# A change to a kernel

A Trainium2 kernel in Tile. Each change is traced through the code before it is run; then its result is given, and at the end why.

## The inputs

From the reference program:

~~~python
D_MODEL = 1024
BATCH = 1
SEQ = 1024
DEPTH = 2
DEC_BATCH = 8
DEC_SEQ = 1
PAST_LEN = 8192
PAGE_SIZE = 128
N_MIXERS = 2
N_LRU = (DEPTH + 1) // 2
N_CMOD = DEPTH // 2
D_RNN = D_MODEL
N_RG_BLOCKS = 4
RG_BLOCK = D_RNN // N_RG_BLOCKS
RG_C = 8.0
LRU_CONV = 4
D_CONV = D_MODEL
CMOD_CONV = 31
D_FF = 3 * D_MODEL
FFN_CONV = 3
N_MEM = 256
XA_HEADS = 4
XA_HEAD_DIM = D_MODEL // XA_HEADS
EPS = 1e-6
kernel_name = "hybrid_rglru_conformer_convffn_step"
_first_inputs = setup_inputs
_narrow_inputs = setup_inputs
~~~

The reference program's inputs, by name, type and shape:

~~~text
x_prompt: float32 [1, 1024, 1024]
x_sample: float32 [8, 1, 1024]
state_lru_h: float32 [1, 8, 1024]
state_lru_conv: float32 [1, 8, 3, 1024]
state_cmod_conv: float32 [1, 8, 30, 1024]
state_ffn_conv: float32 [2, 8, 2, 3072]
cache_mem_k: float32 [2, 8, 256, 4, 256]
cache_mem_v: float32 [2, 8, 256, 4, 256]
mem_prompt: float32 [1, 256, 1024]
norm_mix: float32 [2, 1024]
norm_xa: float32 [2, 1024]
norm_ffn: float32 [2, 1024]
norm_final: float32 [1024]
lru_w_in: float32 [1, 1024, 2048]
lru_conv_w: float32 [1, 4, 1024]
lru_conv_b: float32 [1, 1024]
lru_wa: float32 [1, 4, 256, 256]
lru_ba: float32 [1, 1024]
lru_wx: float32 [1, 4, 256, 256]
lru_bx: float32 [1, 1024]
lru_lambda: float32 [1, 1024]
lru_w_out: float32 [1, 1024, 1024]
cm_w_pw1: float32 [1, 1024, 2048]
cm_b_pw1: float32 [1, 2048]
cm_dw_w: float32 [1, 31, 1024]
cm_dw_b: float32 [1, 1024]
cm_ln_g: float32 [1, 1024]
cm_ln_b: float32 [1, 1024]
cm_w_pw2: float32 [1, 1024, 1024]
mem_norm: float32 [2, 1024]
xa_w_q: float32 [2, 1024, 1024]
xa_w_kv: float32 [2, 1024, 2048]
xa_w_o: float32 [2, 1024, 1024]
ffn_w_up: float32 [2, 1024, 6144]
ffn_conv_w: float32 [2, 3, 3072]
ffn_conv_b: float32 [2, 3072]
ffn_w_down: float32 [2, 3072, 1024]
~~~

## The kernel

This version passes the check below. Parts that the changes do not touch are left out, as marked.

~~~python
from contextlib import ExitStack
import concourse.bass as bass
import concourse.tile as tile
from concourse import mybir
from concourse.masks import make_identity
from concourse._compat import with_exitstack
F32 = mybir.dt.float32
F32R = mybir.dt.float32r
AF = mybir.ActivationFunctionType
ALU = mybir.AluOpType
AX = mybir.AxisListType
PSUM = bass.MemoryType.PSUM
P = 128
D = 1024
KD = 8
NP = 1024
NS = 8
T = NP + NS
CH = 344
NCH = 3
NMEM = 256
# ... lines 22 to 24 left out
ISQ = HD ** -0.5
PASSES = ((0, 0), (0, 1), (1, 0))
GS = 4
NVT = 4
JS = tuple(range(8))
JP = (4, 5, 6, 7)
DW = (6, 3)
SKEW = 1
# ... lines 33 to 38 stand in the diff
NPART = 3
LOOK = 2
RAHEAD = 1
@with_exitstack
def hybrid_step(
    ctx: ExitStack,
    tc: tile.TileContext,
    x_cols, mem_cols, cols_m, cols_a, cols_b, cols_f, cols_c, taps_,
    state_lru_conv, state_cmod_conv, state_ffn_conv, cache_mem_k, cache_mem_v,
    w_kv, w_in, w_gate, w_lout, w_q, w_o, w_up, w_down, w_pw1, w_pw2,
    y_cols, o_lru_h_p, o_lru_conv_p, o_cm_p, o_ffn_p, o_mem_k, o_mem_v,
    o_lru_h_s, o_lru_conv_s, o_cm_s, o_ffn_s,
):
    nc = tc.nc
    ctx.enter_context(tc.manual_schedule())
    V, S, G, PE = nc.vector, nc.scalar, nc.gpsimd, nc.tensor
    cp = ctx.enter_context(tc.tile_pool(name="cp", bufs=1))
    sp = ctx.enter_context(tc.tile_pool(name="sp", bufs=NSLOT))
    wp = ctx.enter_context(tc.tile_pool(name="wp", bufs=1))
# ... lines 58 to 62 left out
        return f"{s}_{uid[0]}"
    def const(shape, name):
        return cp.tile(shape, F32, tag=name, name=name)
    def dram(shape, name):
        return dp.tile(shape, F32, tag=name, name=name)
    def slot(name, shape=None, dt=F32):
        return sp.tile(shape or [P, T], dt, tag="s", name=nm(name))
    def small(name, shape, big=False):
# ... lines 71 to 77 stand in the diff
    def act(out, in_, func=AF.Copy, **kw):
        return S.activation(out=out, in_=in_, func=func, **kw)
    def tt(e, out, a, b, op):
        return e.tensor_tensor(out=out, in0=a, in1=b, op=op)
    def stt(out, a, sc, b, op0=ALU.mult, op1=ALU.add, **kw):
        return V.scalar_tensor_tensor(out=out, in0=a, scalar=sc, in1=b, op0=op0, op1=op1, **kw)
    def bc(ap, axis, shape):
        return ap.unsqueeze(axis).to_broadcast(shape)
    def f32(ap):
        return ap.bitcast(F32)
    ident = const([P, P], "ident")
    make_identity(nc, ident)
    diag = const([P, 32], "diag")
    V.tensor_reduce(out=diag, in_=ident.rearrange("p (t c) -> p c t", t=4), axis=AX.X, op=ALU.add)
    zero = const([P, 32], "zero")
    G.memset(zero, 0.0)
    ones = const([P, P], "ones")
    G.memset(ones, 1.0)
    ones_mean = const([P, P], "ones_mean")
    G.memset(ones_mean, 1.0 / D)
    eps_t = const([P, 1], "eps_t")
    G.memset(eps_t, EPS)
    def part_tiles(name, shape=None):
        return (slot(name + "h", shape, F32R), slot(name + "l", shape, F32R))
    def split(parts, src, scale=None):
        h, l = parts
        if scale is None:
            act(h, src)
            tt(V, l, src, f32(h), ALU.subtract)
        else:
            act(h, src, scale=scale)
            stt(l, src, scale, f32(h), ALU.mult, ALU.subtract)
    def parts_of(name, src, e=None):
        h, l = part_tiles(name, list(src.shape))
        act(h, src)
        tt(e or V, l, src, f32(h), ALU.subtract)
        return (h, l)
    order = []
    def w_cols(key, src, nk=KD, n=P):
        order.append((key, [P, nk, n], src))
    def w_kvs(l):
        for cc in range(4):
            for kp in range(4):
                w_cols(("kv", l, cc, kp), w_kv[l, kp, cc], 2, 512)
# ... lines 122 to 124 left out
    for o in LRU_ORDER:
        i = int(o[1])
        if o[0] == "g":
            order.append((("gates", i), [P, 2, 2, 256], w_gate[i]))
# ... lines 129 to 136 left out
    def w_ffn(l):
        for gi in range(24 // GS):
            for t in range(gi * GS, gi * GS + GS):
                w_cols(("up", l, t), w_up[l, 0, t])
                w_cols(("up", l, 24 + t), w_up[l, 0, 24 + t])
            for m2 in range(4):
                w_cols(("dn", l, gi, m2), w_down[l, gi, m2], GS, 256)
# ... lines 144 to 155 left out
    def load_raw(n):
        while wstate["raw"] < min(n, len(order)):
            key, shape, src = order[wstate["raw"]]
            t = wp.tile(shape, F32, tag="w", name=nm("w"), bufs=NRAW)
            nc.sync.dma_start(out=t, in_=src)
            wraw.append(t)
            wstate["raw"] += 1
    def prep(n):
        while wstate["made"] < min(wstate["cur"] + n, len(order)):
            i = wstate["made"]
            load_raw(i + 1 + RAHEAD)
            h = wp.tile(order[i][1], F32R, tag="wh", name=nm("wh"), bufs=NPART)
            l = wp.tile(order[i][1], F32R, tag="wl", name=nm("wl"), bufs=NPART)
            act(h, wraw[i])
            wmade.append((h, l))
            wstate["made"] += 1
        prep_low(n)
    def prep_low(n):
        while wstate["low"] < min(wstate["made"], wstate["cur"] + max(n - wstate["skew"], 1)):
            i = wstate["low"]
            h, l = wmade[i]
            tt(wstate["eng"], l, wraw[i], f32(h), ALU.subtract)
            wraw[i] = None
            wstate["low"] += 1
    def getw(key, look=LOOK):
        i = wstate["cur"]
        assert order[i][0] == key, (order[i][0], key)
        prep(1 + look)
        wstate["cur"] += 1
        return wmade[i]
    bg = []
# ... lines 187 to 200 stand in the diff
        mms(ps, w, xs, range(len(xs)), range(NCH), hooks)
    def table(name, src, rows):
        t = const([P, KD, sum(n for _, n in rows)], name)
        off, r = {}, 0
        for key, n in rows:
            off[key] = r
            r += n
        return t, off, lambda: G.dma_start(out=t, in_=src)
    colM = const([P, KD, 2], "colM")
    colA, offA, load_a = table("colA", cols_a, _ROWS_A)
    colB, offB, load_b = table("colB", cols_b, _ROWS_B)
    def ca(key, m, i=0, n=1):
        return colA[:, m, offA[key] + i:offA[key] + i + n]
    def cb_(key, m, i=0, n=1):
        return colB[:, m, offB[key] + i:offB[key] + i + n]
    def load_mem(mem, t):
        mem.append(slot("mem", [P, 4, NMEM]))
        nc.sync.dma_start(out=mem[t], in_=mem_cols[t])
    S.dma_start(out=colM, in_=cols_m)
    mem = []
    load_mem(mem, 0)
    load_raw(1)
    load_mem(mem, 1)
    load_raw(NRAW)
    load_a()
    xt = []
    def x_load():
        t = slot("x")
        nc.sync.dma_start(out=t, in_=x_cols[len(xt)])
        xt.append(t)
    mrs = const([P, 2], "mrs")
    def mem_stats():
# ... lines 233 to 235 left out
        tt(V, sq[0], sq[0], sq[1], ALU.add)
        acc = slot("macc", [P, NMEM])
        V.tensor_reduce(out=acc, in_=sq[0].rearrange("p k t -> p t k"), axis=AX.X, op=ALU.add)
        def rest():
            a = aux()
            for t in range(2):
                PE.matmul(a[:, t:t + 1], acc[:, t * P:(t + 1) * P], ones_mean[:, 0:1], start=True, stop=True)
            act(mrs, a[:, 0:2], AF.Sqrt, bias=eps_t)
            V.reciprocal(out=mrs, in_=mrs)
        return rest
    kvd = [dram([NH, P, D], f"kvd{l}") for l in range(2)]
    class KV:
        pass
    def kv_start(l, mem):
        kv = KV()
        kv.l = l
        kv.memg = []
        kv.t = {}
        def half(hf):
            kv.memg.append(part_tiles("memg", [P, 4, NMEM]))
            for m in range(4):
                split([q[:, m, :] for q in kv.memg[hf]], mem[hf][:, m, :], colM[:, 4 * hf + m, l:l + 1])
        half(0)
        prep(1)
        half(1)
        return kv
    def kv_cols(kv, cc, hooks=()):
        ps = mmt()
        if cc % 2 == 0:
            kv.t[cc // 2] = [slot("kvtok", [P, D]) for _ in range(2)]
        for kp in range(4):
            w = getw(("kv", kv.l, cc, kp))
            for k in (2 * kp, 2 * kp + 1):
                for t in range(2):
                    for n, (wi, xi) in enumerate(PASSES):
                        PE.matmul(ps[:, t, :], kv.memg[k // 4][xi][:, k % 4, t * P:(t + 1) * P], w[wi][:, k % 2, :],
                                  start=(k == 0 and n == 0), stop=(k == KD - 1 and n == len(PASSES) - 1))
            if kp < len(hooks):
                hooks[kp]()
        dst = kv.t[cc // 2]
        for t in range(2):
            act(dst[t][:, (cc % 2) * 512:(cc % 2 + 1) * 512], ps[:, t, :], scale=mrs[:, t:t + 1])
        if cc % 2 == 1:
            o = (o_mem_k if cc < 2 else o_mem_v)[kv.l, 0].rearrange("m h d -> m (h d)")
            for t in range(2):
                G.dma_start(out=o[t * P:(t + 1) * P, :], in_=dst[t])
                if cc == 3:
                    G.dma_start(out=kvd[kv.l][:, :, 512 + t * 256:512 + (t + 1) * 256].rearrange("h p c -> p h c"),
                                in_=dst[t].rearrange("p (h c) -> p h c", h=NH))
    def kv_kt(kv):
        kts = {}
        def unit(hf, m):
            if m == 0:
                kts[hf] = slot("KT", [P, 4, NMEM])
            a = aux()
            for d in range(2):
                for t in range(2):
                    c0 = (hf * 4 + m + d) * P
                    PE.transpose(a[:, d * 256 + t * P:d * 256 + (t + 1) * P], kv.t[0][t][:, c0:c0 + P], ident)
            V.tensor_copy(kts[hf][:, m:m + 2, :], a.rearrange("p (d t) -> p d t", d=2))
            if m == 2:
                G.dma_start(out=kvd[kv.l][2 * hf:2 * hf + 2, :, 0:512].rearrange("h p c -> p h c"),
                            in_=kts[hf].rearrange("p (h d) m -> p h (d m)", h=2))
        return [lambda hf=hf, m=m: unit(hf, m) for hf in range(2) for m in (0, 2)]
# ... lines 300 to 304 left out
    def norm_tile(st, m, xm, g):
        if m == 0:
            st["acc"] = slot("acc")
            act(st["acc"], xm, AF.Square)
        else:
            q = slot("sq")
            act(q, xm, AF.Square)
            tt(G, st["acc"], st["acc"], q, ALU.add)
        if g is None:
            return None
        parts = part_tiles("xg")
# ... lines 316 to 363 stand in the diff
                held[1](held[0], r.t)
            fin(ps, r.t)
            pump(2 if i < len(todo) - 1 else 0)
        return r.t
    xd = [x_cols] + [dram([KD, P, T], f"xd{i}") for i in range(1, 5)]
    def spill(i, m, xm):
        S.dma_start(out=xd[i][m], in_=xm)
# ... lines 371 to 374 left out
    st = {}
    xg = []
    def x_tile(m):
        xg.append(norm_tile(st, m, xt[m], ca("mix", m, 0)))
    ms = []
    kv_cols(kv0, 0, [lambda: (x_load(), ms.append(mem_stats())), x_load, lambda: (x_load(), ms[0]())])
    kv_cols(kv0, 1, [lambda: (x_tile(0), x_load(), x_load()), lambda: (x_tile(1), x_load()),
                     lambda: (x_tile(2), x_load()), x_load])
    load_b()
    kt = kv_kt(kv0)
    kv_cols(kv0, 2, [lambda: x_tile(3), lambda: (x_tile(4), kt[0]()), lambda: (x_tile(5), kt[1]()),
                     lambda: (x_tile(6), kt[2]())])
    kv_cols(kv0, 3, [lambda: (x_tile(7), kt[3]())])
    c8 = const([P, 2, KD], "c8")
    lam = colA[:, :, offA["lam"]]
    sc_ = const([P, 6, KD], "sc_")
    act(sc_[:, 0, :], lam, AF.Abs)
    act(sc_[:, 1, :], sc_[:, 0, :], AF.Exp, scale=-1.0)
    V.tensor_scalar(out=sc_[:, 2, :], in0=sc_[:, 1, :], scalar1=1.0, scalar2=None, op0=ALU.add)
    act(sc_[:, 3, :], sc_[:, 2, :], AF.Ln)
    V.tensor_scalar(out=sc_[:, 4, :], in0=sc_[:, 2, :], scalar1=-1.0, scalar2=None, op0=ALU.add)
    tt(V, sc_[:, 4, :], sc_[:, 1, :], sc_[:, 4, :], ALU.subtract)
    V.reciprocal(out=sc_[:, 5, :], in_=sc_[:, 2, :])
    tt(V, sc_[:, 4, :], sc_[:, 4, :], sc_[:, 5, :], ALU.mult)
    tt(V, sc_[:, 3, :], sc_[:, 3, :], sc_[:, 4, :], ALU.add)
    V.tensor_scalar(out=sc_[:, 5, :], in0=lam, scalar1=-1.0, scalar2=0.0, op0=ALU.mult, op1=ALU.max)
    tt(V, sc_[:, 3, :], sc_[:, 3, :], sc_[:, 5, :], ALU.add)
    V.tensor_scalar(out=c8[:, 0, :], in0=sc_[:, 3, :], scalar1=8.0, scalar2=None, op0=ALU.mult)
    V.tensor_scalar(out=c8[:, 1, :], in0=sc_[:, 3, :], scalar1=-8.0, scalar2=None, op0=ALU.mult)
    lru_s = const([P, KD, NS], "lru_s")
    tmp = slot("tmp", [P, KD, NS, 3])
    tt(V, tmp, colA[:, :, offA["stc"]:offA["stc"] + 24].rearrange("p m (b t) -> p m b t", t=3),
       bc(colA[:, :, offA["cw"]:offA["cw"] + 3], 2, [P, KD, NS, 3]), ALU.mult)
    V.tensor_reduce(out=lru_s, in_=tmp, axis=AX.X, op=ALU.add)
# ... lines 409 to 418 left out
        def fin(ps, rstd, mid=None):
# ... lines 420 to 430 left out
    def gate_hooks(b):
        w = getw(("gates", b), look=0)
        hk = {}
# ... lines 434 to 444 left out
    def lru_chain(b):
        js = (2 * b, 2 * b + 1)
        a, a2 = {}, {}
        def one():
            for j in js:
# ... lines 450 to 453 left out
                th = sgm[(0, j)]
# ... lines 455 to 458 left out
        def two():
            for j in js:
                th = sgm[(0, j)]
# ... lines 462 to 477 left out
    def gate_fin(j):
        def fin(ps, rstd, mid=None):
            g = slot("gate")
            tt(V, v3(g), ps[:, :, 0:CH], v3(rstd), ALU.mult)
# ... lines 482 to 484 left out
            def rest():
                tt(V, g, g, yl[j], ALU.mult)
                op[j] = parts_of("op", g)
            late.append(rest)
        return fin
    wstate["skew"] = 1
    rstd = lead(st, [(("r0", xg), rec_fin(0)), (("r1", xg), rec_fin(1))])
    o = [n for n in LRU_ORDER[2:]]
    pieces = []
    while o:
        n = o.pop(0)
        w = getw(n)
        hk, blk = None, None
        if o and o[0][0] == "g":
            blk = int(o.pop(0)[1])
            hk = gate_hooks(blk)
        if len(pieces) == 1:
            hk = hk or {}
            hk.setdefault(0, []).append(pieces.pop(0))
        ps = mmt()
        step(ps, w, xg, hk)
        prep(1 + LOOK)
        def mid():
# ... lines 508 to 510 left out
            if blk is not None:
                pieces.extend(lru_chain(blk))
                pieces.pop(0)()
        (rec_fin if n[0] == "r" else gate_fin)(int(n[1]))(ps, rstd, mid)
    flush()
    def out_proj(key, ops, g, src, dst, done=(), hooks={}, pair=None):
        st = {}
        xg = []
# ... lines 519 to 529 stand in the diff
            else:
                ps = mmt()
                step(ps, getw(key + (m,)), ops, hooks.get(m))
            xm = xs[m]
            tt(V, v3(xm), ps[:, :, 0:CH], v3(xm), ALU.add)
            xg.append(norm_tile(st, m, xm, g(m)))
            spill(dst, m, xm)
            if m + 2 < KD:
                xs.append(reload(src, m + 2))
        return st, xg
    wstate["skew"] = 0
    st, xg = out_proj(("lout",), [op[j] for j in range(8)], lambda m: cb_("xa", m, 0), 0, 1)
    def cols_to_rows(stash, n, name):
        r = slot(name, [n, D])
        for g in range(2):
            a = aux()
            for i in range(4):
                PE.transpose(a[0:n, i * P:(i + 1) * P], stash[:, 4 * g + i, :], ident)
            act(r[:, g * 512:(g + 1) * 512], a[0:n, :])
        return r
    def lru_states():
        r = cols_to_rows(lstash, 20, "lrows")
        G.dma_start(out=o_lru_conv_p[0, 0], in_=r[0:3, :])
        G.dma_start(out=o_lru_conv_s[0, :, 2, :], in_=r[3:11, :])
        G.dma_start(out=o_lru_h_p[0], in_=r[11:12, :])
        G.dma_start(out=o_lru_h_s[0], in_=r[12:20, :])
        G.dma_start(out=o_lru_conv_s[0, :, 0:2, :], in_=state_lru_conv[0, :, 1:3, :])
    pm = const([P, 2, NS, 32], "pm")
    G.memset(pm, 0.0)
    def attention(l, st, xg, g_next, src, dst, hooks=None):
        qd = dram([NS, NH, HD], f"qd{l}")
        od = dram([4, P, NP], f"od{l}")
        q, q8, o = {}, {}, {}
        osm = small("osm", [P, KD, NS])
        class Head:
            def __init__(self, h):
                self.h = h
                self.raw = kv_head(l, h)
                self.mx, self.p, self.PT, self.x2 = {}, {}, {}, {}
            def KVh(self):
                self.kv = part_tiles("kvp", [P, D])
                act(self.kv[0], self.raw)
            def KVl(self):
                tt(V, self.kv[1], self.raw, f32(self.kv[0]), ALU.subtract)
# ... lines 574 to 598 left out
            def T(self, i):
# ... lines 600 to 614 left out
                    o[m] = slot("of", [P, NP]) if spilled else part_tiles("o")
# ... lines 616 to 694 left out
            def X6(self):
                h = self.h
                a = aux()
                for d in range(2):
                    PE.transpose(a[:, d * P:(d + 1) * P], self.os[:, d * P:(d + 1) * P], ident)
                av = a[:, 0:256].rearrange("p (d g r) -> p d g r", d=2, g=4)[:, :, :, 0:2]
                V.tensor_copy(osm[:, 2 * h:2 * h + 2, :].rearrange("p d (r g) -> p d g r", g=4), av)
        def q_fin(m):
            def fin(ps, rstd):
                t = slot("qf")
                tt(V, v3(t), ps[:, :, 0:CH], v3(rstd), ALU.mult)
                q8[m] = small("q8", [P, NS])
                V.tensor_copy(q8[m], t[:, NP:T])
                hi, lo = q[m] = part_tiles("q")
                act(hi, t)
                if m % 2 and m > 1:
                    H[m // 2].KVl()
                tt(V, lo, t, f32(hi), ALU.subtract)
            return fin
        H = {}
        def merge(*ds):
            out = {}
            for d in ds:
                for k, v in d.items():
                    out.setdefault(k, []).extend(v)
            return out
        def hooksA(h):
            f = H[h]
            hk = {2: [lambda: f.S(0)], 3: [lambda: f.S(1)], 4: [lambda: f.N(0), lambda: f.S(2)],
                  5: [lambda: f.N(1), lambda: f.T(0), lambda: f.X2k(0)], 6: [lambda: f.S(3), lambda: f.N(2)],
                  7: [lambda: f.T(1), lambda: f.N(3)]}
            if h >= 1:
                e = H[h - 1]
                hk = merge({2: [e.X3]}, hk, {5: [e.X5a]})
            return hk
        def hooksB(h):
            f = H[h]
            hk = {0: [lambda: H.update({h + 1: Head(h + 1)})], 1: [f.X1, lambda: f.X2q(0)], 2: [lambda: f.T(2)],
                  3: [lambda: f.Vp(0, 0), lambda: f.X2a(4)], 4: [lambda: f.T(3), lambda: f.Vp(1, 0), lambda: f.X2b(0, 0)],
                  5: [lambda: f.Vp(0, 1), lambda: f.X2b(0, 1)],
                  6: [lambda: f.Vp(1, 1), lambda: f.X2b(4, 0), lambda: H[h + 1].KVh()],
                  7: [lambda: f.X2b(4, 1)]}
            if h >= 1:
                e = H[h - 1]
                hk = merge({3: [e.X4]}, hk, {5: [e.X5b], 6: [e.X6]})
            if h == 2:
# ... lines 741 to 747 stand in the diff
            w = getw(("q", l, m), look=LOOK if m < 2 else 0)
            h = m // 2 - 1
            hk = {}
            if h >= 0:
# ... lines 752 to 761 stand in the diff
                q_fin(0)(held, r.t)
            q_fin(m)(ps, r.t)
        f, e = H[3], H[2]
        raws = [slot("oraw") for m in range(4)]
        def o_load(m):
            nc.sync.dma_start(out=raws[m][:, 0:NP], in_=od[m])
        def o_hi(m):
            o[m] = ops[m] = part_tiles("o")
            act(o[m][0][:, 0:NP], raws[m][:, 0:NP])
        def o_lo(m):
            h, lo = o[m]
            tt(V, lo[:, 0:NP], raws[m][:, 0:NP], f32(h)[:, 0:NP], ALU.subtract)
        def run(ps, w, *ks):
            for k in ks:
                mms(ps, w, ops, (k,), (0, 1), first=4, last=7)
        o_load(0)
        o_load(1)
        f.X2k(0)
        ps0 = mmt()
        w0 = getw(("o", l, 0), look=0)
        ops = [o.get(m) for m in range(KD)]
        e.Vp(1, 1)
        run(ps0, w0, 4)
# ... lines 785 to 790 stand in the diff
        o_load(2)
        o_load(3)
        f.X2q(0)
        f.X2a(4)
        f.X5a()
        o_lo(0)
        run(ps0, w0, 5)
# ... lines 798 to 800 left out
        run(ps1, w1, 5)
# ... lines 802 to 807 left out
        run(ps0, w0, 0)
        f.T(0)
        run(ps1, w1, 0)
        f.S(3)
        run(ps0, w0, 1)
        f.N(2, V)
        f.T(1)
        o_hi(3)
        run(ps1, w1, 1)
# ... lines 817 to 820 left out
        run(ps0, w0, 2)
        f.N(3, V)
        f.T(2)
        f.X2b(0, 1)
        f.Vp(1, 0)
        run(ps1, w1, 2)
        f.T(3)
# ... lines 828 to 830 left out
        run(ps0, w0, 3)
        f.Vp(0, 1)
        f.X3()
        run(ps1, w1, 3)
        e.X6()
        f.Vp(1, 1)
        prep(LOOK - 1)
        ops = [o[m] for m in range(KD)]
        run(ps0, w0, 6)
        f.X4()
        run(ps1, w1, 6)
        run(ps0, w0, 7)
# ... lines 843 to 848 stand in the diff
            tt(V, d[1], osm[:, m, :], f32(d[0]), ALU.subtract)
        mms(ps0, w0, ops, range(KD), (2,))
        mms(ps1, w1, ops, range(KD), (2,))
        return out_proj(("o", l), ops, g_next, src, dst, [ps0, ps1], hooks or {})
    fstash = const([P, 24, 10], "fstash")
    ffn_s = const([P, 2, KD, NS, 3], "ffn_s")
    sin = {}
# ... lines 856 to 858 left out
    def ffn_states_in():
        colF = sin["F"]
        for l in range(2):
            prod = slot("prod", [P, KD, NS, 3])
            for t in range(2):
# ... lines 864 to 866 left out
                tt(V, d, s, bc(w, 2, [P, KD, NS, 3]), ALU.mult)
            tt(V, ffn_s[:, l], ffn_s[:, l], prod, ALU.add)
    def ffn(l, st, xg, g_next, src, dst, hooks={}):
        nst, nxg = {}, []
        x = []
        ngrp = 24 // GS
        acts = {}
        cs = {}
        def g_fin(t):
            th, jj = t // KD, t % KD
            def fin(ps, rstd):
                g = slot("g")
                tt(V, v3(g), ps[:, :, 0:CH], v3(rstd), ALU.mult)
                G.tensor_copy(fstash[:, t, :], g[:, NP - 2:T])
                wv = [cb_("fw", jj, l * 9 + tap * 3 + th) for tap in range(3)]
                c = slot("c")
                act(c, g, AF.Identity, scale=wv[2], bias=cb_("fb", jj, l * 3 + th))
                conv_taps(c, g, [(1, wv[1]), (2, wv[0])], NP)
                tt(V, c[:, NP:T], c[:, NP:T], ffn_s[:, l, jj, :, th], ALU.add)
                act(c, c, AF.Gelu_apprx_tanh)
                tt(G, c, c, rstd, ALU.mult)
                cs[t] = c
            return fin
        def u_fin(t):
            def fin(ps, rstd):
# ... lines 892 to 895 left out
        rstd = None
        for gi in range(ngrp):
            todo = []
            for t in range(gi * GS, gi * GS + GS):
                todo += [((("up", l, t), xg), g_fin(t)), ((("up", l, 24 + t), xg), u_fin(t))]
            if gi == 0:
                rstd = lead(st, todo)
                for m in range(KD):
                    x.append(reload(src, m))
            else:
                for (key, xs), fin in todo:
                    ps = mmt()
                    step(ps, getw(key), xs)
                    fin(ps, rstd)
            a = [acts.pop(t) for t in range(gi * GS, gi * GS + GS)]
            if gi == ngrp - 1 and g_next is None:
                last_down(l, a, x)
                return
            for m in range(KD):
                ps = mmt()
                if m % 2 == 0:
                    w = getw(("dn", l, gi, m // 2))
                c0 = (m % 2) * P
                step(ps, [p[:, :, c0:c0 + P] for p in w], a, hooks.get(m) if gi == ngrp - 1 else None)
                tt(V, v3(x[m]), ps[:, :, 0:CH], v3(x[m]), ALU.add)
                if gi == ngrp - 1:
                    nxg.append(norm_tile(nst, m, x[m], g_next(m) if g_next else None))
                    if dst is not None:
                        spill(dst, m, x[m])
        return nst, nxg, x
    def last_down(l, a, x):
        w = []
        prep_low(len(order))
        for m2 in range(4):
            i = wstate["cur"]
            wstate["cur"] += 1
            if i < len(wmade):
                w.append(wmade[i])
                continue
            load_raw(i + 1)
            parts = part_tiles("wd", [P, GS, 256])
            split(parts, wraw[i])
            w.append(parts)
            wmade.append(parts)
            wstate["made"] += 1
            wstate["low"] += 1
        turn = [0]
        def bank():
            turn[0] += 1
            return aux() if turn[0] % 2 else mmt()[:, 0, :]
        def norm(r, n, acc):
            rs = slot("rs", [P, n])
            def stats():
                sm = bank()
                PE.matmul(sm[:, 0:n], ones_mean, acc, start=True, stop=True)
                act(rs, sm[:, 0:n], AF.Sqrt, bias=eps_t)
            def out(m):
                xm = x[m][:, r]
                tt(G if m % 2 else V, xm, xm, rs, ALU.mult)
                (nc.sync, S)[m % 2].dma_start(out=y_cols[m, :, r], in_=xm)
            return [stats, lambda: V.reciprocal(out=rs, in_=rs)] + [lambda m=m: out(m) for m in range(KD)]
        todo = []
        for c in range(NCH):
            r = slice(LAST[c], LAST[c + 1])
            n = LAST[c + 1] - LAST[c]
            acc = slot("acc", [P, n])
            q = None
            for m in range(KD):
                ps = bank()
                for k in range(GS):
                    for i, (wi, xi) in enumerate(PASSES):
                        PE.matmul(ps[:, 0:n], w[m // 2][wi][:, k, (m % 2) * P:(m % 2 + 1) * P], a[k][xi][:, r],
                                  start=(k == 0 and i == 0), stop=(k == GS - 1 and i == len(PASSES) - 1))
                xm = x[m][:, r]
                tt(V, xm, ps[:, 0:n], xm, ALU.add)
                if q is not None:
                    tt(V, acc, acc, q, ALU.add)
                    q = None
                if m == 0:
                    act(acc, xm, AF.Square)
                else:
                    q = slot("sq", [P, n])
                    act(q, xm, AF.Square)
                    if m == KD - 1:
                        tt(V, acc, acc, q, ALU.add)
                act(xm, xm, scale=cb_("fin", m))
                if m >= 1:
                    for _ in range(min(len(todo), 1 if m < 3 else 2)):
                        todo.pop(0)()
                if c == 0 and m == 3:
                    ffn_states_out(l)
            todo += norm(r, n, acc)
        for f in todo:
            f()
    def ffn_states_out(l):
        for th in range(3):
            r = slot("frows", [10, D])
            for g in range(2):
                a = aux()
                for i in range(4):
                    PE.transpose(a[0:10, i * P:(i + 1) * P], fstash[:, th * KD + 4 * g + i, :], ident)
                act(r[:, g * 512:(g + 1) * 512], a[0:10, :])
            G.dma_start(out=o_ffn_p[l, 0, :, th * D:(th + 1) * D], in_=r[0:2, :])
            G.dma_start(out=o_ffn_s[l, :, 1, th * D:(th + 1) * D], in_=r[2:10, :])
        G.dma_start(out=o_ffn_s[l, :, 0, :], in_=state_ffn_conv[l, :, 1, :])
    cm_s = const([P, KD, NS], "cm_s")
    tapc = const([P, KD - NVT, 32], "tapc")
    G.dma_start(out=tapc, in_=taps_[:, NVT:])
    def cm_states_load():
        for hf in range(2):
            sin[hf] = slot("colC", [P, KD, 120])
            nc.sync.dma_start(out=sin[hf], in_=cols_c[hf])
    def cm_states_in(hf):
        colC = sin[hf]
        pc = slot("pc", [P, KD, 4, 30])
        tt(V, pc, colC.rearrange("p m (b t) -> p m b t", t=30),
           bc(colB[:, :, offB["dw"]:offB["dw"] + 30], 2, [P, KD, 4, 30]), ALU.mult)
        V.tensor_reduce(out=cm_s[:, :, hf * 4:(hf + 1) * 4], in_=pc, axis=AX.X, op=ALU.add)
    st, xg = attention(0, st, xg, lambda m: cb_("ffn", m, 0), 1, 2,
                       {2: {0: [ffn_states_load], 4: [lru_states]}, 3: {4: [ffn_states_in]}})
    st, xg, _ = ffn(0, st, xg, lambda m: ca("mix", m, 1), 2, 3,
                    {0: {0: [cm_states_load]}, 1: {3: [lambda: cm_states_in(0)]}, 2: {3: [lambda: cm_states_in(1)]}})
    cstash = const([P, KD, 38], "cstash")
    cc, sgs = {}, {}
# ... lines 1020 to 1022 left out
    def chain(j, g):
        cc[j] = slot("dc")
        def start():
            act(cc[j], g, AF.Identity, scale=cb_("dw", j, 30), bias=cb_("dwb", j))
            tt(V, cc[j][:, NP:T], cc[j][:, NP:T], cm_s[:, j, :], ALU.add)
        dve.append([start] + [lambda s_=s_: conv_taps(cc[j], g, [(s_, cb_("dw", j, 30 - s_))], NP)
# ... lines 1029 to 1037 left out
    def taps_out(j, g):
        nc.sync.dma_start(out=gd[j][:, 0:32], in_=zero)
        nc.sync.dma_start(out=gd[j][:, 32:], in_=g[:, 0:NP])
        sgs[("s", j)] = small("gs", [P, NS])
        V.tensor_copy(sgs[("s", j)], g[:, NP:T])
    def taps_w(j):
        w = tap_w[j] = slot("tw", [P, 32, 32])
        tt(V, w, bc(diag, 1, [P, 32, 32]), bc(tapc[:, j - NVT, :], 2, [P, 32, 32]), ALU.mult)
    def taps_in(j):
        tap_x[j] = []
        for g in range(4):
            tap_x[j].append(slot("tx"))
            b = gd[j][32 * g:32 * g + 32, :]
            src = bass.AP(b.tensor, b.offset + 21, [[1, 4], [32 + NP, 32], [1, T]])
            G.dma_start(out=tap_x[j][g], in_=src)
    def taps(j, c):
        if c == 0:
            cc[j] = slot("dc")
        a = aux()
        for q in range(8):
            lo = max(0, 4 * q - 8) if c == 0 else 0
            s0 = 512 * c + 8 - 4 * q + lo
            for g in range(4):
                PE.matmul(a[32 * g:32 * g + 32, lo:512], tap_w[j][:, 4 * q + g, :],
                          tap_x[j][g][:, s0:s0 + 512 - lo],
                          start=(q == 0), stop=(q == 7), tile_position=(0, 32 * g))
        act(cc[j][:, c * 512:(c + 1) * 512], a, AF.Identity, bias=cb_("dwb", j))
        if c == 1:
            V.tensor_scalar(out=cc[j][:, NP:T], in0=sgs.pop(("s", j)), scalar1=cb_("dw", j, 30),
                            scalar2=cb_("dwb", j), op0=ALU.mult, op1=ALU.add)
            tt(V, cc[j][:, NP:T], cc[j][:, NP:T], cm_s[:, j, :], ALU.add)
    def b_fin(j):
        def fin(ps, rstd):
            sg = sgs[j] = slot("sg")
            tt(V, v3(sg), ps[:, :, 0:CH], v3(rstd), ALU.mult)
            act(sg, sg, AF.Sigmoid, bias=cb_("cmb", j, 1))
            dve_work(DW[0])
        return fin
    def a_fin(j):
        def fin(ps, rstd):
            g = slot("glu")
            tt(V, v3(g), ps[:, :, 0:CH], v3(rstd), ALU.mult)
            stt(g, g, cb_("cmb", j, 0), sgs.pop(j), ALU.add, ALU.mult)
            V.tensor_copy(cstash[:, j, :], g[:, NP - 30:T])
            if j < NVT:
                chain(j, g)
            else:
                taps_out(j, g)
            dve_work(DW[0])
        return fin
    todo = []
    for j in JS:
        todo += [((("pw1", 8 + j), xg), b_fin(j)), ((("pw1", j), xg), a_fin(j))]
# ... lines 1091 to 1112 stand in the diff
        taps(JP[i], 0)
        tick()
        if i + 1 < len(JP):
            taps_in(JP[i + 1])
        taps(JP[i], 1)
        tick()
    prep(3)
    for i in range(len(JP)):
        tap_tile(i)
    adds = [lambda j=j: mean_add(j) for j in JS[:NVT - 1] + JP + JS[NVT - 1:NVT]]
# ... lines 1123 to 1129 left out
    accv, z = {}, []
    def mean_of(c):
        a = aux()
        PE.matmul(a[:, 0:CH], ones_mean, accm[0][:, c * CH:(c + 1) * CH], start=True, stop=True)
        act(mean[:, c * CH:(c + 1) * CH], a[:, 0:CH])
    def centre(i):
        if i < KD:
            tt(V, cc[i], cc[i], mean, ALU.subtract)
        j = i - 1
        if 0 <= j < KD:
            accv[j] = slot("accv")
            act(accv[j], cc[j], AF.Square)
        j = i - 2
# ... lines 1143 to 1167 stand in the diff
    st, xg = attention(1, st, xg, lambda m: cb_("ffn", m, 1), 4, 1)
    ffn(1, st, xg, None, 1, None)
_OUTS = [
    (KD, P, T), (1, 1, D), (1, 1, 3, D), (1, 1, 30, D), (2, 1, 2, 3 * D),
    (2, 1, NMEM, NH, HD), (2, 1, NMEM, NH, HD), (1, NS, D), (1, NS, 3, D), (1, NS, 30, D), (2, NS, 2, 3 * D),
]
_ROWS_A = (("mix", 2), ("cw", 4), ("cb", 1), ("ba", 1), ("bx", 1), ("lam", 1), ("stc", 24), ("sth", 8))
_ROWS_B = (("cmb", 2), ("dw", 31), ("dwb", 1), ("lng", 1), ("lnb", 1), ("xa", 2), ("ffn", 2), ("fin", 1),
           ("fw", 18), ("fb", 6))
def _lay_out(i):
    import numpy as np
    def cols(*rows):
# ... lines 1180 to 1189 left out
    out = dict(
        x_cols=np.concatenate([w["x_prompt"][0], w["x_sample"][:, 0]]).T.reshape(KD, P, T),
        mem_cols=w["mem_prompt"][0].T.reshape(2, 4, P, NMEM).transpose(0, 2, 1, 3),
        cols_m=cols(w["mem_norm"]),
        cols_a=cols(w["norm_mix"], w["lru_conv_w"], w["lru_conv_b"], w["lru_ba"], w["lru_bx"], w["lru_lambda"],
                    w["state_lru_conv"], w["state_lru_h"]),
        cols_b=cols(w["cm_b_pw1"], w["cm_dw_w"], w["cm_dw_b"], w["cm_ln_g"], w["cm_ln_b"], w["norm_xa"],
                    w["norm_ffn"], w["norm_final"], w["ffn_conv_w"], w["ffn_conv_b"]),
        cols_f=cols(w["state_ffn_conv"]),
        cols_c=cols(w["state_cmod_conv"]).reshape(P, KD, 2, 120).transpose(2, 0, 1, 3),
        taps=shifts.reshape(8, 4, KD, 4, 32)[:, ::-1].transpose(1, 4, 2, 0, 3).reshape(P, KD, 32),
        state_lru_conv=w["state_lru_conv"], state_cmod_conv=w["state_cmod_conv"],
        state_ffn_conv=w["state_ffn_conv"], cache_mem_k=w["cache_mem_k"], cache_mem_v=w["cache_mem_v"],
# ... lines 1203 to 1205 left out
        w_up=blocks(w["ffn_w_up"], 8, P), w_down=blocks(w["ffn_w_down"], GS, 256),
# ... lines 1207 to 1212 left out
def kernel(**inputs):
# ... lines 1214 to 1218 left out
    for name, a in _lay_out(inputs).items():
        arrays[f"in_{name}_dram"] = a
        args.append(nc.dram_tensor(f"in_{name}_dram", a.shape, mybir.dt.from_np(a.dtype), kind="ExternalInput").ap())
    for i, shape in enumerate(_OUTS):
        args.append(nc.dram_tensor(f"out_{i}_dram", shape, F32, kind="ExternalOutput").ap())
# ... lines 1224 to 1227 left out
~~~

## The check

Each version is built for the chip and then run in the instruction-level simulator with its race detector on. The run must end, and the outputs must be finite and agree with the reference within bounds. A version can fail by a data race, a semaphore race, a deadlock, NaN or inf, wrong values, a read of memory that it has not written, or a refusal by the build. The simulator fills memory that was never written with NaN and refuses most reads of bytes that still belong to an earlier tile. Tile gives a tile its slot at its first write; tiles of one tag take their slots in the order in which the code first writes them, while other ready work may be reordered; a deadlock over slots is found when the kernel is built.

## Change 1, to the kernel above

~~~diff
--- before.py
+++ after.py
@@ -33,6 +33,9 @@
 GH = (2, 4, 5, 6)
 PK = (5, 4)
 TAIL = 8
+CM = 0
+PQ = 3
+WK = (0, 1, 2)
 LAST = (0, 392, 776, 1032)
 NSLOT = 38
 NRAW = 3
@@ -71,7 +74,13 @@
         return sp.tile(shape, F32, tag="mb" if big else "m", name=nm(name), bufs=3 if big else 10)
     def mmt():
         return pp.tile([P, NCH, 512], F32, tag="mm", name=nm("mm"))
+    spare = []
+    flip = [0]
     def aux():
+        if spare:
+            flip[0] += 1
+            if flip[0] % 2:
+                return spare[flip[0] // 2 % len(spare)]
         return pp.tile([P, 512], F32, tag="aux", name=nm("aux"))
     def v3(t):
         return t.rearrange("p (c t) -> p c t", c=NCH)
@@ -187,14 +196,15 @@
     def pump(n=None):
         for _ in range(len(bg) if n is None else min(n, len(bg))):
             bg.pop(0)()
-    def mms(ps, w, xs, ks, chunks, hooks=None, first=0, last=None):
+    def mms(ps, w, xs, ks, chunks, hooks=None, first=0, last=None, passes=(0, 1, 2)):
         last = len(xs) - 1 if last is None else last
         for k in ks:
-            for n, (wi, xi) in enumerate(PASSES):
+            for n in passes:
+                wi, xi = PASSES[n]
                 for c in chunks:
                     PE.matmul(
                         ps[:, c, 0:CH], w[wi][:, k, :], xs[k][xi][:, c * CH:(c + 1) * CH],
-                        start=(k == first and n == 0), stop=(k == last and n == len(PASSES) - 1))
+                        start=(k == first and n == 0), stop=(k == last and n == passes[-1]))
             for f in (hooks or {}).get(k, ()):
                 f()
     def step(ps, w, xs, hooks=None):
@@ -316,48 +326,28 @@
         split(parts, xm, g)
         return parts
     class Rms:
-        def __init__(self, accs):
+        def __init__(self, *accs):
             self.accs = accs
-        def first(self):
+            self.t = slot("rstd")
+        def part(self, c):
+            cols = slice(c * CH, (c + 1) * CH)
             a = aux()
-            for c in range(9):
-                lo = min(c * P, T - P)
-                for i, acc in enumerate(self.accs):
-                    PE.matmul(a[:, c:c + 1], acc[:, lo:lo + P], ones_mean[:, 0:1],
-                              start=(i == 0), stop=(i == len(self.accs) - 1))
-            r9 = small("r9", [P, 16])
-            act(r9[:, 0:9], a[:, 0:9], AF.Sqrt, bias=eps_t)
-            V.reciprocal(out=r9[:, 0:9], in_=r9[:, 0:9])
-            self.dg = []
-            for g in range(2):
-                dg = slot("dg", [P, 4, P])
-                tt(V, dg, bc(ident, 1, [P, 4, P]), bc(r9[:, 4 * g:4 * g + 4], 2, [P, 4, P]), ALU.mult)
-                self.dg.append(dg.rearrange("p c t -> p (c t)"))
-            dg = small("dg2", [P, NS])
-            V.tensor_scalar(out=dg, in0=ident[:, P - NS:P], scalar1=r9[:, 8:9], scalar2=None, op0=ALU.mult)
-            self.dg.append(dg)
-            self.r9 = r9
-        def second(self):
-            out = slot("rstd")
-            for g in range(3):
-                n = 512 if g < 2 else NS
-                b = aux()
-                PE.matmul(b[:, 0:n], ones, self.dg[g], start=True, stop=True)
-                act(out[:, g * 512:g * 512 + n], b[:, 0:n])
-            self.t = out
-            return out
+            for i, acc in enumerate(self.accs):
+                PE.matmul(a[:, 0:CH], ones_mean, acc[:, cols], start=(i == 0), stop=(i == len(self.accs) - 1))
+            act(self.t[:, cols], a[:, 0:CH], AF.Sqrt, bias=eps_t)
+            V.reciprocal(out=self.t[:, cols], in_=self.t[:, cols])
     def lead(st, todo, hooks={}):
-        r = Rms([st["acc"]])
+        r = Rms(st["acc"])
         held = None
         for i, ((key, xs), fin) in enumerate(todo):
             ps = mmt()
             w = getw(key)
             hk = {k: list(v) for k, v in hooks.get(i, {}).items()}
             if i == 1:
-                hk.setdefault(3, []).insert(0, r.second)
+                for c in range(NCH):
+                    hk.setdefault(WK[c], []).insert(0, lambda c=c: r.part(c))
             step(ps, w, xs, hk)
             if i == 0:
-                r.first()
                 held = (ps, fin)
                 continue
             if i == 1:
@@ -519,11 +509,14 @@
         xs = [reload(src, 0), reload(src, 1)]
         if pair:
             done = [mmt(), mmt()]
-            w = [getw(key + (0,)), getw(key + (1,), look=0)]
+            w = [getw(key + (0,), look=1), getw(key + (1,), look=0)]
             for k in range(KD):
                 pair(k)
-                for m in range(2):
-                    mms(done[m], w[m], ops, [k], range(NCH), last=KD - 1)
+                if k == PQ:
+                    prep(LOOK)
+                for n in ((0, 2), (1,)):
+                    for m in range(2):
+                        mms(done[m], w[m], ops, [k], range(NCH), last=KD - 1 if n == (1,) else KD, passes=n)
         for m in range(KD):
             if m < len(done):
                 ps = done[m]
@@ -741,7 +734,7 @@
                 hk[6].pop(0)
                 hk[5].append(f.X5a)
             return hk
-        r = Rms([st["acc"]])
+        r = Rms(st["acc"])
         held = None
         for m in range(KD):
             ps = mmt()
@@ -752,10 +745,10 @@
                 pk = {PK[m % 2]: [lambda: prep(LOOK)]}
                 hk = merge(hooksA(h), pk) if m % 2 == 0 else merge(pk, hooksB(h))
             if m == 1:
-                hk = {3: [r.second, lambda: H.update({0: Head(0)})], 7: [lambda: H[0].KVh(), lambda: H[0].KVl()]}
+                hk = {3: [lambda: H.update({0: Head(0)})], 7: [lambda: H[0].KVh(), lambda: H[0].KVl()]}
+                hk = merge({WK[c]: [lambda c=c: r.part(c)] for c in range(NCH)}, hk)
             step(ps, w, xg, hk)
             if m == 0:
-                r.first()
                 held = ps
                 continue
             if m == 1:
@@ -785,6 +778,7 @@
         ps1 = mmt()
         w1 = getw(("o", l, 1), look=0)
         run(ps1, w1, 4)
+        spare.extend([ps0[:, 2, :], ps1[:, 2, :]])
         f.X1()
         o_hi(0)
         f.S(0)
@@ -843,6 +837,7 @@
         f.X5b()
         run(ps1, w1, 7)
         f.X6()
+        spare.clear()
         for m in range(KD):
             d = [x_[:, NP:T] for x_ in o[m]]
             V.tensor_copy(d[0], osm[:, m, :])
@@ -1091,22 +1086,22 @@
     mem = []
     kv1 = []
     lead(st, todo, {0: {0: [lambda: (load_mem(mem, 0), load_mem(mem, 1))], 6: [lambda: kv1.append(kv_start(1, mem))]},
-                    1: {2: [lambda: taps_w(JP[0]), lambda: taps_w(JP[1])], 5: [lambda: taps_w(JP[2])],
-                        7: [lambda: taps_w(JP[3])]},
-                    2: {5: [lambda: ffn_states_out(0)]}, 14: {4: [lambda: taps_in(JP[0])]}})
+                    2: {5: [lambda: ffn_states_out(0)]}, 3: {2: [lambda: taps_w(JP[0]), lambda: taps_w(JP[1])]},
+                    4: {2: [lambda: taps_w(JP[2])], 5: [lambda: taps_w(JP[3])]}, 14: {4: [lambda: taps_in(JP[0])]}})
     kv1 = kv1[0]
     def cm_states_out():
         r = cols_to_rows(cstash, 38, "crows")
         G.dma_start(out=o_cm_p[0, 0], in_=r[0:30, :])
         G.dma_start(out=o_cm_s[0, :, 29, :], in_=r[30:38, :])
         G.dma_start(out=o_cm_s[0, :, 0:29, :], in_=state_cmod_conv[0, :, 1:30, :])
-    accm = [None]
+    accm = [None, None]
     def mean_add(j):
         if accm[0] is None:
-            accm[0] = slot("accm")
-            V.tensor_copy(accm[0], cc[j])
-        else:
-            tt(V, accm[0], accm[0], cc[j], ALU.add)
+            accm[0] = cc[j]
+            return
+        m = slot("accm") if accm[1] is None else accm[1]
+        tt(V, m, accm[0], cc[j], ALU.add)
+        accm[0] = accm[1] = m
     def tick():
         dve_work(DW[1])
     def tap_tile(i):
@@ -1143,25 +1138,37 @@
         if 2 <= j < KD:
             tt((G, V)[j % 2], accv[j % 2], accv[j % 2], accv.pop(j), ALU.add)
     def z_step(s):
+        j = s - 2
+        if 0 <= j < KD:
+            tt(V, z[j][1], cc[j], f32(z[j][0]), ALU.subtract)
         if s < KD:
-            tt(V, cc[s], cc[s], r.t, ALU.mult)
+            tt(V, cc[s], cc[s], r[0].t, ALU.mult)
         j = s - 1
         if 0 <= j < KD:
             act(cc[j], cc[j], AF.Silu, scale=cb_("lng", j), bias=cb_("lnb", j))
             z.append(part_tiles("z"))
             act(z[j][0], cc[j])
-        j = s - 2
-        if 0 <= j < KD:
-            tt(V, z[j][1], cc[j], f32(z[j][0]), ALU.subtract)
     tail(TAIL)
     kv_cols(kv1, 0, [lambda: tail(2), lambda: tail(2), lambda: tail(2), lambda: tail(300)])
-    kv_cols(kv1, 1, [lambda: [mean_of(c) for c in range(NCH)], lambda: (centre(0), centre(1)), lambda: (centre(2), centre(3)),
-                     lambda: (centre(4), centre(5))])
-    r = Rms([])
+    def ahead(*fs):
+        def run():
+            prep(1 + LOOK)
+            for f in fs:
+                f()
+        return run
+    def cen(*i):
+        return ahead(*[lambda j=j: centre(j) for j in i])
+    def aft(*i):
+        return lambda: [centre(j) for j in i]
+    CC = (aft, cen)[CM]
+    kv_cols(kv1, 1, [ahead(lambda: [mean_of(c) for c in range(NCH)]), CC(0, 1), CC(2, 3), CC(4, 5)])
+    r = []
+    def rms_start():
+        r.append(Rms(accv[0], accv[1]))
     kt = kv_kt(kv1)
-    kv_cols(kv1, 2, [lambda: (centre(6), centre(7)), lambda: (centre(8), centre(9), kt[0]()),
-                     kt[1], lambda: (r.accs.extend([accv[0], accv[1]]), r.first(), kt[2]())])
-    kv_cols(kv1, 3, [r.second, lambda: (kt[3](), z_step(0)), lambda: z_step(1), lambda: z_step(2)])
+    kv_cols(kv1, 2, [CC(6, 7), CC(8, 9), lambda: (kt[0](), kt[1]()), lambda: (rms_start(), r[0].part(0), r[0].part(1))])
+    kv_cols(kv1, 3, [lambda: (r[0].part(2), kt[2](), kt[3]()), lambda: z_step(0), lambda: z_step(1)])
+    z_step(2)
     z_step(3)
     st, xg = out_proj(("pw2",), z, lambda m: cb_("xa", m, 1), 3, 4, pair=lambda k: z_step(k + 4))
     cm_states_out()
~~~

### Trace

1. The diff, in order.
- Constants `CM = 0`, `PQ = 3`, `WK = (0, 1, 2)`.
- `aux()` may hand out `spare` entries, which are third-bank views of `mm` tiles.
- `mms` gains `passes`; start and stop flags are recomputed.
- `Rms` is rewritten: one `rstd` slot, three `part(c)` calls, each with one `aux` bank and 344 columns. `r9`, `dg` and `dg2` go.
- `lead` and `attention` call `r.part` as hooks of the second tile.
- `out_proj`'s pair branch: first `getw` with `look=1`, `prep(LOOK)` at k = 3, and split passes. This touches tags `w`, `wh`, `wl`.
- `spare.extend` and `spare.clear` in the attention tail.
- `taps_w` hooks move later; `accm` starts as an alias of `cc[0]`.
- `z_step` is reordered; the `kv_cols` hooks for layer 1 are rearranged with `ahead`, `cen`, `aft`.

2. `Rms.part`. Does every column of `rstd` get written before it is read? c = 0, 1, 2 cover 0:344, 344:688 and 688:1032, which is T = 1032. One part is 344 × 4 = 1376 bytes, inside a 2 KiB bank. In `lead` the hooks sit at k = 0, 1, 2 of tile 1, and `held[1](held[0], r.t)` stands after `step`. All columns are written by then. The matmul with `ones_mean` as stationary operand puts the mean on every partition, so the result needs no second broadcast; Sqrt on ScalarE and reciprocal on VectorE are legal on it.

3. `attention`: `merge({WK[c]: [lambda c=c: r.part(c)] ...}, hk)` keeps keys 3 and 7 and adds 0, 1, 2. `c` is bound by default argument. Closed by that binding.

4. `spare`. Is the third bank of `ps0` or `ps1` live? `run` passes chunks `(0, 1)` only, and chunk 2 is first used by `mms(ps0, w0, ops, range(KD), (2,))` after `spare.clear()`. That call starts at k = 0, n = 0, so it clears its own bank; the Trainium skill's PSUM page says a first matmul clears only its own 2 KiB bank, so banks 0 and 1 keep their sums. flip 1 gives `spare[0]`, 2 a pool tile, 3 `spare[1]`, 4 a pool tile, 5 `spare[0]`. A view held across four calls would be overwritten; the bodies of S, X1 and most others are left out, so this stays undecided. The printed `X6` evacuates at once.

5. `mms` with `passes`. Pair branch, k = 0: passes (0, 2) with `last=KD`, start at n = 0, no stop. Then (1,), with no start. At k = 7 pass (1,) has stop at n = 1 = `passes[-1]`. Sums are complete: three passes per k for both m. Default callers keep n = 0 start and n = 2 stop.

6. `z_step` order. `z_step(k + 4)` runs before the matmuls of k. k = 0: z_step(4) writes `z[2][1]`, scales `cc[4]`, and writes `z[3][0]`. `z[0][1]` came at z_step(2), after `z[0]` was appended at z_step(1). k = 4: z_step(8) writes `z[6][1]` and, by `act`, `z[7][0]`. k = 5: z_step(9) writes `z[7][1]`. All parts precede their reads.

7. Mean and variance. `accm[0] = cc[0]`, then the next call makes a new slot holding the sum, and later calls add into that slot; `mean_of` reads the slot, and `cc[0]` is unharmed. centre(0) to centre(9) all run: (0,1), (2,3), (4,5), (6,7), (8,9). The last accumulate, j = 7, is in centre(9), before `rms_start`. `z_step` uses `r[0].t` after part(2), the first hook of `kv_cols(kv1, 3)`.

8. `ahead` calls `prep(1 + LOOK)` with one weight just consumed: with current index i, cur = i + 1, so it makes up to i + 3. The tile i + 3 takes the `wh` slot of i, whose matmuls of that kp are already issued before the hook. No circular wait there.

9. The pair branch's weights. `wh` and `wl` have `bufs=NPART`, 3. Let w0 have index c. The last kv `getw` (index c − 1) used the default look 2, so `prep(3)` left made = c + 2: w0 and w1 exist. `getw(key + (0,), look=1)` calls `prep(2)` with cur = c, nothing new, then cur = c + 1. `getw(key + (1,), look=0)` calls `prep(1)`, nothing new, then cur = c + 2.

10. k = 3: `prep(LOOK)` is `prep(2)`, bound cur + 2 = c + 4. It makes c + 2, which takes the slot of c − 1 (the last kv weight, finished), and then c + 3. Slots now wanted: c, c + 1, c + 2, c + 3, which is four on three. c + 3 must take the slot of w0.

11. When is w0's slot free? w0 is `w[0]`, read by `mms(done[m], w[m], ops, [k], ...)` at every k up to 7. So `act(h, wraw[i])` for c + 3, a ScalarE instruction written at k = 3, waits for PE matmuls of k = 7. Those read `z[7][0]`, written by `act(z[j][0], cc[j])` on ScalarE at k = 4, after the waiting `act` in program order. The Trainium skill's PSUM page states the ScalarE queue is strict FIFO. ScalarE waits for PE, and PE waits for a ScalarE instruction behind it: a cycle.

12. Could the later `act` be placed ahead of the blocked one? The kernel enters `tc.manual_schedule()`, and its hooks are placed by hand, which points to code order per engine; if ready work could be moved ahead, the cycle would open. The attention tail, which also holds two weights w0 and w1, calls `prep(LOOK - 1)`, one new weight: 2 + 1 = 3. The old pair branch made w0, w1, w2 by look 2 and nothing more while both were held: also 3. `PK`'s `prep(LOOK)` holds one weight: 1 + 2 = 3. Only the new call reaches 4.

13. Raw side: `load_raw(i + 1 + RAHEAD)` for i = c + 3 asks for index c + 4; raws c + 2, c + 3, c + 4 fit `NRAW` 3. That adds no escape and no further fault.

14. Moved `taps_w`: tiles 3 and 4 of `lead`, well before `tap_tile`; slots of tag `s` shift in time, with no overflow that printed lines show.

15. Weighing. The numerics and the new PSUM views look sound where printed. The fourth weight at `PQ` needs a slot held until k = 7 while ScalarE work for k = 4 and later stands behind it. The forecast is a slot deadlock, found by the build; the remaining doubt is whether the scheduler would move the later `act` forward.

Verdict before the run: it deadlocks (chance of passing: 13 in 100).

### Result

The version deadlocked.

~~~text
DeadlockException: Deadlock detected!
Tile wh_1389_14302 (needed by I-14304, InstActivation from kernel.py::88) is waiting for a slot of tag 'wh' of pool 'wp' (bufs=3); all of that tag's slots are held by wh_1362_14154, wh_1367_14177, wh_1386_14297.
If the tiles on a line above must be live at the same time, raise bufs= for their tag or give some of them another tag.
  line 1231, in kernel: with tile.TileContext(nc) as tc:
~~~

## Trying a fix

Steps 10 and 11 hold: wh_1362, wh_1367 and wh_1386 are w0, w1 and the first weight of `prep(LOOK)` at `PQ`, and wh_1389 is its second, the fourth on three slots. A repair must let that call make only one weight.

~~~diff
--- before.py
+++ after.py
@@ -514,5 +514,5 @@
                 pair(k)
                 if k == PQ:
-                    prep(LOOK)
+                    prep(LOOK - 1)
                 for n in ((0, 2), (1,)):
                     for m in range(2):
~~~

With `cur` at c + 2, `prep(1)` makes only c + 2, in the slot of the finished last kv weight, for `wh` and `wl` alike. The weight c + 3 comes at `getw` for m = 2, after the last matmuls of w0 and w1 in program order, so no cycle remains. The remaining risk is a hidden fault: pressure on tag `s`, or a `spare` view held too long in left-out bodies. Chance of passing: 82 in 100.

The patched version passed the check.

The pass confirms that one new weight at `PQ` fits, and no second fault shows; the patched version was not run on a chip. The patch cures the fault. It gives up making the second weight ahead at k = 3: `getw` for m = 2 makes it. "A repair must let that call make only one weight" is too strong: by the printed lines, keeping `prep(LOOK)` but calling it at k = 5 or later would also open the cycle, since `z_step(9)` has then written `z[7][1]` and no part of `z` is left to be written behind it. That form was not run.

## Why change 1 failed

The deciding rule is a count with an order. `bufs=NPART` bounds the held tiles plus the newly made ones, and a tile's first write waits for the last use of the tile whose slot it takes. The bound stands in the code and the wait is Tile's rule; the message confirms the count and the holders. That ScalarE work for `z[7][0]` stands behind the waiting `act` is read from the code, not from the message. Before change 1, `look=2` made one weight beyond the two that the pair loop holds, and no `prep` stood inside the loop.

On a chip. The build stops while the instructions are being ordered, so no program exists and nothing reaches a chip.

The trace in hindsight. The right cause was reached. Steps 10 and 11 decided it, and both hold.

Step 12 leaned on a guess about `tc.manual_schedule()`; the deadlock shows that the later `act` was not moved far enough ahead to open the cycle.

Step 4 left open whether a `spare` view outlives four `aux` calls, the bodies being left out. The failing version stopped in the build; the patched version ran with those lines unchanged and passed, so the check finds no fault in them.

To carry over. When a prefetch call is moved into a loop that still holds several tiles of a rotating tag, count held plus newly made tiles against `bufs`. If the sum is larger, check whether the holder's last reader needs, directly or through other engines, work queued behind the new write on the engine that makes it.
